# A change to a kernel

A Trainium2 kernel in Tile. Each change is traced through the code before it is run; then its result is given, and at the end why.

## The reference

~~~python
import math
import jax
import jax.numpy as jnp
from jax import lax
import numpy as np
D_MODEL = 1024
BATCH = 1
SEQ = 2048
DEPTH = 1
HEAD_DIM = 64
A_Q_HEADS = 8
A_KV_HEADS = 2
A_WINDOW = 128
B_GROUPS = ((128, 1), (512, 4), (2048, 16))
B_HEADS_PER_GROUP = 8
A_WIDTH = A_Q_HEADS * HEAD_DIM
B_WIDTH = B_HEADS_PER_GROUP * HEAD_DIM
N_BRANCHES = 2
N_BUCKETS = 32
MAX_DISTANCE = 1024
REL_HEADS = A_Q_HEADS + len(B_GROUPS) * B_HEADS_PER_GROUP
PROJ_SIZES = (A_WIDTH, A_KV_HEADS * HEAD_DIM, A_KV_HEADS * HEAD_DIM,
              len(B_GROUPS) * B_WIDTH, len(B_GROUPS) * B_WIDTH, len(B_GROUPS) * B_WIDTH,
              A_WIDTH, B_WIDTH, N_BRANCHES * D_MODEL)
IN_WIDTH = sum(PROJ_SIZES)
EPS = 1e-6
NEG_INF = -1e30
kernel_name = "hybrid_gated_window_dilated_attention_block"
def rms_norm(x, gain):
    xf = x.astype(jnp.float32)
    y = xf * lax.rsqrt(jnp.mean(xf * xf, axis=-1, keepdims=True) + EPS)
    return (y * gain.astype(jnp.float32)).astype(x.dtype)
def t5_bucket(rel):
    half = N_BUCKETS // 2
    max_exact = half // 2
    ret = (rel > 0).astype(jnp.int32) * half
    n = jnp.abs(rel)
    nf = jnp.maximum(n, max_exact).astype(jnp.float32)
    large = max_exact + (jnp.log(nf / max_exact) / math.log(MAX_DISTANCE / max_exact)
                         * (half - max_exact)).astype(jnp.int32)
    large = jnp.minimum(large, half - 1)
    return ret + jnp.where(n < max_exact, n, large)
def banded_attention(q, k, v, half_window, stride, bias_table, sink):
    bsz, L, H, dh = q.shape
    KV = k.shape[2]
    G = H // KV
    blk = half_window
    nb = -(-L // blk)
    Lp = nb * blk
    pad = Lp - L
    qb = jnp.pad(q, ((0, 0), (0, pad), (0, 0), (0, 0))).reshape(bsz, nb, blk, KV, G, dh)
    def windows(t):
        tp = jnp.pad(t, ((0, 0), (blk, blk + pad), (0, 0), (0, 0))).reshape(bsz, nb + 2, blk, KV, dh)
        return jnp.concatenate([tp[:, :-2], tp[:, 1:-1], tp[:, 2:]], axis=2)
    kw = windows(k)
    vw = windows(v)
    scores = jnp.einsum('bnqkgd,bnmkd->bkgnqm', qb, kw).astype(jnp.float32)
    qi = jnp.arange(blk)
    mi = jnp.arange(3 * blk)
    rel = mi[None, :] - blk - qi[:, None]
    bias = bias_table[t5_bucket(rel * stride)]
    bias = bias.transpose(2, 0, 1).reshape(KV, G, 1, blk, 3 * blk).astype(jnp.float32)
    blocks = jnp.arange(nb)[:, None, None] * blk
    qpos = blocks + qi[None, :, None]
    kpos = blocks - blk + mi[None, None, :]
    valid = (kpos >= 0) & (kpos < L) & (jnp.abs(kpos - qpos) <= half_window)
    logits = jnp.where(valid, scores + bias, NEG_INF)
    lse = jax.nn.logsumexp(logits, axis=-1)
    if sink is not None:
        lse = jnp.logaddexp(lse, sink.astype(jnp.float32).reshape(KV, G, 1, 1))
    probs = jnp.exp(logits - lse[..., None])
    out = jnp.einsum('bkgnqm,bnmkd->bnqkgd', probs.astype(v.dtype), vw)
    out = out.reshape(bsz, Lp, H, dh)[:, :L]
    lse = lse.transpose(0, 3, 4, 1, 2).reshape(bsz, Lp, H)[:, :L]
    return out, lse
def dilated_group(q, k, v, window, dilation, bias_table):
    bsz, S, H, dh = q.shape
    L = S // dilation
    def to_sub(t):
        return t.reshape(bsz, L, dilation, H, dh).transpose(0, 2, 1, 3, 4).reshape(bsz * dilation, L, H, dh)
    out, lse = banded_attention(to_sub(q), to_sub(k), to_sub(v), window // (2 * dilation),
                                dilation, bias_table, None)
    out = out.reshape(bsz, dilation, L, H, dh).transpose(0, 2, 1, 3, 4).reshape(bsz, S, H, dh)
    lse = lse.reshape(bsz, dilation, L, H).transpose(0, 2, 1, 3).reshape(bsz, S, H)
    return out, lse
def head_rms_norm(t, gain):
    return rms_norm(t, gain)
def setup_inputs(seed: int = 0) -> dict:
    key = jax.random.key(seed)
    ks = jax.random.split(key, 16)
    f32 = jnp.float32
    x = jax.random.normal(ks[0], (BATCH, SEQ, D_MODEL), f32)
    norm_gain = 1.0 + 0.02 * jax.random.normal(ks[1], (DEPTH, D_MODEL), f32)
    w_in = jax.random.normal(ks[2], (DEPTH, D_MODEL, IN_WIDTH), f32) * D_MODEL ** -0.5
    q_norm_a = 1.0 + 0.02 * jax.random.normal(ks[3], (DEPTH, HEAD_DIM), f32)
    k_norm_a = 1.0 + 0.02 * jax.random.normal(ks[4], (DEPTH, HEAD_DIM), f32)
    q_norm_b = 1.0 + 0.02 * jax.random.normal(ks[5], (DEPTH, HEAD_DIM), f32)
    k_norm_b = 1.0 + 0.02 * jax.random.normal(ks[6], (DEPTH, HEAD_DIM), f32)
    sink_a = 0.5 * jax.random.normal(ks[7], (DEPTH, A_Q_HEADS), f32)
    rel_bias = 0.5 * jax.random.normal(ks[8], (N_BUCKETS, REL_HEADS), f32)
    w_branch_a = jax.random.normal(ks[9], (DEPTH, A_WIDTH, D_MODEL), f32) * A_WIDTH ** -0.5
    w_branch_b = jax.random.normal(ks[10], (DEPTH, B_WIDTH, D_MODEL), f32) * B_WIDTH ** -0.5
    b_merge = 0.1 * jax.random.normal(ks[11], (DEPTH, N_BRANCHES, D_MODEL), f32)
    w_out = jax.random.normal(ks[12], (DEPTH, D_MODEL, D_MODEL), f32) * D_MODEL ** -0.5
    return {"x": x, "norm_gain": norm_gain, "w_in": w_in, "q_norm_a": q_norm_a,
            "k_norm_a": k_norm_a, "q_norm_b": q_norm_b, "k_norm_b": k_norm_b,
            "sink_a": sink_a, "rel_bias": rel_bias, "w_branch_a": w_branch_a,
            "w_branch_b": w_branch_b, "b_merge": b_merge, "w_out": w_out}
def reference(x, norm_gain, w_in, q_norm_a, k_norm_a, q_norm_b, k_norm_b, sink_a,
              rel_bias, w_branch_a, w_branch_b, b_merge, w_out):
    bsz, S, D = x.shape
    n_groups = len(B_GROUPS)
    scale = HEAD_DIM ** -0.5
    split_idx = [int(i) for i in np.cumsum(PROJ_SIZES)[:-1]]
    for layer in range(DEPTH):
        h = rms_norm(x, norm_gain[layer])
        proj = h @ w_in[layer]
        qa, ka, va, qb, kb, vb, ga, gb, mg = jnp.split(proj, split_idx, axis=-1)
        qa = head_rms_norm(qa.reshape(bsz, S, A_Q_HEADS, HEAD_DIM), q_norm_a[layer]) * scale
        ka = head_rms_norm(ka.reshape(bsz, S, A_KV_HEADS, HEAD_DIM), k_norm_a[layer])
        va = va.reshape(bsz, S, A_KV_HEADS, HEAD_DIM)
        ya, _ = banded_attention(qa, ka, va, A_WINDOW, 1, rel_bias[:, :A_Q_HEADS], sink_a[layer])
        ya = ya.reshape(bsz, S, A_WIDTH) * jax.nn.silu(ga)
        qb = head_rms_norm(qb.reshape(bsz, S, n_groups, B_HEADS_PER_GROUP, HEAD_DIM), q_norm_b[layer]) * scale
        kb = head_rms_norm(kb.reshape(bsz, S, n_groups, B_HEADS_PER_GROUP, HEAD_DIM), k_norm_b[layer])
        vb = vb.reshape(bsz, S, n_groups, B_HEADS_PER_GROUP, HEAD_DIM)
        outs = []
        lses = []
        for g, (window, dilation) in enumerate(B_GROUPS):
            c0 = A_Q_HEADS + g * B_HEADS_PER_GROUP
            o, l = dilated_group(qb[:, :, g], kb[:, :, g], vb[:, :, g], window, dilation,
                                 rel_bias[:, c0:c0 + B_HEADS_PER_GROUP])
            outs.append(o)
            lses.append(l)
        alpha = jax.nn.softmax(jnp.stack(lses, axis=0), axis=0)
        yb = jnp.sum(alpha[..., None].astype(x.dtype) * jnp.stack(outs, axis=0), axis=0)
        yb = yb.reshape(bsz, S, B_WIDTH) * jax.nn.silu(gb)
        br_a = ya @ w_branch_a[layer]
        br_b = yb @ w_branch_b[layer]
        gates = jax.nn.sigmoid(mg.reshape(bsz, S, N_BRANCHES, D).astype(jnp.float32)
                               + b_merge[layer].astype(jnp.float32)).astype(x.dtype)
        merged = gates[:, :, 0] * br_a + gates[:, :, 1] * br_b
        x = x + merged @ w_out[layer]
    return x
_drawn_inputs = setup_inputs
def setup_inputs(seed=0):
    import zlib
    import numpy as np
    out = dict(_drawn_inputs(seed))
    spreads = {}
    factors = {'norm_gain': 8.0,
     'q_norm_a': 8.0,
     'k_norm_a': 8.0,
     'q_norm_b': 8.0,
     'k_norm_b': 8.0,
     'sink_a': 8.0,
     'rel_bias': 3.027,
     'b_merge': 8.0}
    for name, (base, spread) in spreads.items():
        noise = np.random.default_rng([zlib.crc32(name.encode()), seed]).standard_normal(out[name].shape)
        drawn = base * np.exp(spread * noise) if base else spread * noise
        out[name] = jnp.asarray(drawn.astype(out[name].dtype))
    for name, factor in factors.items():
        out[name] = (out[name] * factor).astype(out[name].dtype)
    return out
~~~

## The kernel

This version passes the check below. Parts that the changes do not touch are left out, as marked.

~~~python
from contextlib import ExitStack
import heapq
import numpy as np
import concourse.bass as bass
import concourse.tile as tile
from concourse import mybir
from concourse.masks import make_identity
F32 = mybir.dt.float32
F16 = mybir.dt.float16
I32 = mybir.dt.int32
AF = mybir.ActivationFunctionType
OP = mybir.AluOpType
# ... lines 13 to 15 left out
S = 2048
D = 1024
NT = S // 128
NCH = D // 128
# ... lines 20 to 26 left out
SE = S + 256
NG = 12
def unit_order():
    us = [("A", 0, 0)]
    for p in range(4):
        us.append(("B", p, 1))
        if p == 0:
            us.append(("A", 1, 0))
        us.append(("B", p, 2))
        us.append(("B", p, 0))
    return us
UNITS = unit_order()
NU = len(UNITS)
# ... lines 40 to 46 left out
A_MERGE = (0.085, 0.224, 0.51, 0.59, 1.398, 0.699)
B_MERGE = (-0.037, 0.133, 0.333, 0.507, 0.665, 0.991)
Y_PART = (-0.02, 0.571, 0.797, 0.981, 1.031)
GATE = (-0.062, 0.084, 0.255)
W_STEP = (0.1, 0.6, 1.9, 0.445, 4.186, 0.117, 0.301)
W_MAX = (3.542, 3.596)
G_PREP = (5.907,)
# ... lines 54 to 62 stand in the diff
X_G = (7.5, 15.282, 45.87)
X_GP = (2.1, 5.694, 7.094, 7.694, 8.894, 10.194)
X_GS = 6.5
X_W = (14.0, 38.0, 48.0, 1.1, 4.8, 5.2, 6.3, 0.6, 50.255)
X_TH = (0.8, 2.173, 3.5)
XT_BUFS = 14
KQ_BUFS = 6
# ... lines 70 to 73 left out
def block_kernel(tc, x, w_units, w_gate, w_mrg, w_out, w_bra, w_brk, gain, qkg, sink, bias_a, bias_b, b_merge, out):
    nc = tc.nc
    V = nc.vector
    A = nc.scalar
    G = nc.gpsimd
    T = nc.tensor
    es = ExitStack()
    cst = es.enter_context(tc.tile_pool(name="cst", bufs=1))
    xs = ExitStack()
    xp = xs.enter_context(tc.tile_pool(name="xp", bufs=1, side="right"))
    wps = ExitStack()
    wp = wps.enter_context(tc.tile_pool(name="wp", bufs=2, side="right"))
    sm = es.enter_context(tc.tile_pool(name="sm", bufs=4))
    us = es.enter_context(tc.tile_pool(name="us", bufs=1))
# ... lines 88 to 92 left out
    dr = es.enter_context(tc.tile_pool(name="dr", bufs=1, space=DRAM))
# ... lines 94 to 98 left out
    XH = xp.tile([128, NCH, SE], F16, name="XH")
    XL = xp.tile([128, NCH, SE], F16, name="XL")
# ... lines 101 to 117 left out
    def split_tiles(u):
        wfull[u] = [wp.tile([128, 3584], F16, name=f"w{k}") for k in "hl"]
        return [t[:, :3072].rearrange("p (a b) -> p a b", b=384) for t in wfull[u]]
    def w_load(u, parts=(0, 1, 2, 3)):
        if u not in wtiles:
            wtiles[u] = [raw_tile()]
        raw = wtiles[u][0]
        src, n = (w_units[u], 384) if u < NU else (w_mrg[u - NU], 256)
        for i in parts:
            nc.sync.dma_start(out=raw[:, 2 * i:2 * i + 2, :n], in_=src[:, 2 * i:2 * i + 2, :])
# ... lines 128 to 148 left out
    def w_square(u, i):
        raw = wtiles[u][0]
# ... lines 151 to 153 left out
        c = slice(2 * i, 2 * i + 2)
        A.activation(wtiles[u][2][:, c, :n], raw[:, c, :n], AF.Square, accum_out=wtiles[u][3][:, i:i + 1])
    def w_sum(u):
        ps = norm_sum(wtiles[u][3][:])
        if ps is None:
            return False
        wtiles[u][3] = ps
    def w_pow(u):
        raw, wh, wl, ps = wtiles[u]
        s, inv = norm_pow(ps)
        wtiles[u] = [raw, s, inv, wh, wl]
    def w_hi(u, i):
        n = 384 if u < NU else 256
        raw, s, inv, wh, wl = wtiles[u]
        c = slice(2 * i, 2 * i + 2)
        A.activation(wh[:, c, :n], raw[:, c, :n], AF.Copy, scale=s[:])
    def w_lo(u, i):
        n = 384 if u < NU else 256
        raw, s, inv, wh, wl = wtiles[u]
        c = slice(2 * i, 2 * i + 2)
        V.scalar_tensor_tensor(wl[:, c, :n], raw[:, c, :n], s[:], wh[:, c, :n], OP.mult, OP.subtract)
# ... lines 175 to 186 left out
    def rs_guess(a, n):
        y = sm.tile([128, 10], F32, name="rs_y")
        A.activation(y[:, :n], a, AF.Ln)
        A.activation(y[:, :n], y[:, :n], AF.Exp, scale=-0.5)
# ... lines 191 to 203 left out
    zd = [dr.tile([2, S, 132], F32, name=f"zd{p}") for p in range(4)]
    ytd = dr.tile([8, 128, S], F32, name="ytd")
    gtd = [dr.tile([128, S], F32, name=f"gtd{c}") for c in range(2)]
    mgd = dr.tile([2, 8, 128, S], F32, name="mgd")
    ymx = us.tile([128, 32], F32, name="ymx")
    ys, yi = {}, {}
    main = ExitStack()
    gps = ExitStack()
    gp = gps.enter_context(tc.tile_pool(name="gp", bufs=1, side="right"))
    pj_p = main.enter_context(tc.tile_pool(name="pj", bufs=2, space=PSUM))
    s_p = main.enter_context(tc.tile_pool(name="sp", bufs=3, space=PSUM))
    pt_p = main.enter_context(tc.tile_pool(name="pt", bufs=1, space=PSUM))
    norm_bank = [lambda: pt_p.tile([128, 512], F32, name="pt")]
    pv_p = main.enter_context(tc.tile_pool(name="pv", bufs=2, space=PSUM))
    order = ExitStack()
    order.enter_context(tc.manual_schedule())
    def tproj(ps, wh, wl, c0, q, nch=NCH, XHt=XH, XLt=XL, ch0=0):
        for f in tproj_list(ps, wh, wl, c0, q, nch, XHt, XLt, ch0):
            f()
    def tproj_list(ps, wh, wl, c0, q, nch=NCH, XHt=XH, XLt=XL, ch0=0):
        n = 3 * nch
        ts = slice(512 * q, 512 * q + 512)
        out = []
        for ch in range(ch0, ch0 + nch):
            for w, xx in ((wh, XHt), (wh, XLt), (wl, XHt)):
                i = len(out)
                out.append(lambda w=w, xx=xx, ch=ch, i=i: T.matmul(
# ... lines 231 to 233 left out
    def g_load(c, raw=None):
        if raw is None:
            raw = sp0.tile([128, NCH, 128], F32, name="graw", bufs=2)[:]
        nc.sync.dma_start(out=raw, in_=w_gate[c])
        gw[c] = [raw]
    def g_square(c):
        gh = sp0.tile([128, NCH, 128], F16, name="gh", bufs=2)
        gl = sp0.tile([128, NCH, 128], F16, name="gl", bufs=2)
# ... lines 242 to 244 left out
    def g_sum(c):
        ps = norm_sum(gw[c][3][:], 1)
        if ps is None:
            return False
        gw[c][3] = ps
    def g_pow(c):
        raw, gh, gl, ps = gw[c]
# ... lines 252 to 254 left out
        gw[c] = (gh, gl, ih, raw, s)
    def g_hi(c):
        gh, gl, ih, raw, s = gw[c]
        A.activation(gh[:], raw, AF.Copy, scale=s[:])
    def g_lo(c):
        gh, gl, ih, raw, s = gw[c]
        V.scalar_tensor_tensor(gl[:], raw, s[:], gh[:], OP.mult, OP.subtract)
# ... lines 262 to 267 left out
    def gate_steps(ps, c, q, ih, m):
        th = []
        def tanh():
            th.append(gp.tile([128, 512], F32, name="yo", bufs=3))
            if m is None:
                A.activation(th[0][:], ps[:], AF.Tanh, scale=ih[:])
            else:
                i = 8 * (m % 2) + m // 2
                A.activation(th[0][:], ps[:], AF.Tanh, bias=bmh[:, i:i + 1], scale=ih[:])
        def gate():
            if m is None:
# ... lines 279 to 281 left out
        def store():
            d = gtd[c][:] if m is None else mgd[m % 2, m // 2]
            nc.sync.dma_start(out=d[:, 512 * q:512 * q + 512], in_=th[0][:])
            done.add(("gt", c, q))
        return tanh, gate, store
    heap, seq = [], [0]
    def at(t, f, *args):
        seq[0] += 1
        heapq.heappush(heap, (t, seq[0], f, args))
    now = [0.0]
    def until(t):
        while heap and heap[0][0] <= t:
            now[0], _, f, args = heapq.heappop(heap)
            f(*args)
    def chain(steps):
        steps = sorted(steps, key=lambda e: e[0])
        done = [0]
        def go(k):
            if done[0] < k or steps[k][1](*steps[k][2:]) is False:
# ... lines 301 to 303 left out
        for k, e in enumerate(steps):
            at(e[0], go, k)
    st = ExitStack()
    sp0 = st.enter_context(tc.tile_pool(name="sp0", bufs=1))
# ... lines 308 to 311 left out
    GT, ISIG, NSIG = [], [], []
# ... lines 313 to 326 left out
    def x_square(t):
# ... lines 328 to 330 left out
        jk = sp0.tile([128, D], F16, name="jk")
# ... lines 332 to 346 left out
    def gain_scale():
# ... lines 348 to 351 left out
        gp2.append(ucol())
        gi2.append(ucol())
# ... lines 354 to 360 left out
    def x_hi(t, h):
        A.activation(XH[:, 4 * h:4 * h + 4, 128 * t:128 * t + 128], xps[t, h][:], AF.Copy)
    def x_lo(t, h):
        ts = slice(128 * t, 128 * t + 128)
        V.tensor_tensor(XL[:, 4 * h:4 * h + 4, ts], xps[t, h][:], XH[:, 4 * h:4 * h + 4, ts], OP.subtract)
        done.add(("x", t, h))
    def x_again(t, X):
        G.tensor_copy(X[:, :, S + 128 * t:S + 128 * t + 128], X[:, :, 128 * t:128 * t + 128])
    def head_gain(b):
# ... lines 370 to 379 left out
        GT.append(g)
        ISIG.append(isig)
        NSIG.append(nsig)
# ... lines 383 to 393 left out
    for t in range(NT):
# ... lines 395 to 406 left out
        if t < 2:
            for k in range(2):
                at(ready_time(t) + 1.0 + 1.2 * k, x_again, t, (XH, XL)[k])
# ... lines 410 to 428 left out
    pos = 0
    for q in range(4):
        ready = ready_time(4 * q + 3) + .1
        pos = max(pos, ready)
        until(pos)
        assert all(("x", t, h) in done for t in range(4 * q, 4 * q + 4) for h in range(2))
        for c in range(2):
            mm, after = g_step(c, q)
            pos = stream(pos, 5.2, mm)
# ... lines 438 to 442 left out
    wk = main.enter_context(tc.tile_pool(name="wk", bufs=2, reuse_waits="tile"))
    bp = main.enter_context(tc.tile_pool(name="bp", bufs=1, reuse_waits="tile"))
    def xclass(X, g, r):
        return X[:].rearrange("p c (j d) -> p c d j", d=DIL[g])[:, :, r, :]
    class Unit:
# ... lines 448 to 474 left out
        def bias_load(self):
            big = self.u % 2 == 0
# ... lines 477 to 488 left out
    class Pair:
# ... lines 490 to 493 left out
        def matmuls(self, i):
# ... lines 495 to 497 left out
            for a, b, aligned in ((0, 128, True), (128, 384, False)) if un.shift else ((0, 384, True),):
                h, lo = subset(0, un.g, r, c, aligned), subset(1, un.g, r, c, aligned)
# ... lines 500 to 550 left out
        def scale(self):
# ... lines 552 to 560 left out
        def hi(self):
            n = 2 * self.nh
            self.q = self.rw[:, :n * HD].rearrange("p (s h e) -> p s h e", s=2, e=HD)
            A.activation(self.sp[:, :, :self.nh, 0, :], self.q, AF.Copy)
        def lo(self):
            sp, nh = self.sp, self.nh
            V.tensor_tensor(sp[:, :, :nh, 1, :], self.q, sp[:, :, :nh, 0, :], OP.subtract)
# ... lines 568 to 571 left out
        def turn(self):
            for i, s in enumerate(self.subsets):
                if self.un.shift and s[1] == 0:
                    kq = wk.tile([128, 6, 128], F16, name="kq0", bufs=3)
                else:
                    kq = wk.tile([128, 6, 128], F16, name="kq", bufs=KQ_BUFS)
                nc.sync.dma_start_transpose(out=kq[:], in_=self.sp[:, i].rearrange("p a b c -> p (a b c)"))
                self.un.kq[s] = kq
    class Item:
        def __init__(self, un, r, i, h0):
# ... lines 582 to 584 left out
            if un.kind == "A":
                cs = [c for c in (i - 1, i, i + 1) if 0 <= c < n]
                self.keys = [((0, c), 0, 128) for c in cs]
                self.b0 = 128 * (cs[0] - i + 1)
            elif n == 1:
                cs = [0]
                self.keys = [((r, 0), 0, 128)]
                self.b0 = 64
            else:
                cs = [i, (i + 1) % n]
                self.keys = [((r, i), 0 if i else 64, 128), ((r, (i + 1) % n), 0, 128 if i + 1 < n else 64)]
                self.b0 = self.p0 = 0 if i else 64
            self.segs = [(r, c) for c in cs]
            self.W = sum(b - a for _, a, b in self.keys)
            self.width = 128 * len(cs)
        def plan(self, s):
            un = self.un
            steps = (self.room, self.logits, self.maxima, self.exps, self.hi, self.lo, self.turn)
# ... lines 603 to 640 left out
        def maxima(self):
# ... lines 642 to 644 left out
            for j in range(2):
                V.tensor_tensor_reduce(out=self.pv[:, j, self.p0:self.p0 + W], in0=self.sv[j],
                                       in1=un.bias[:, self.h0 + j, self.b0:self.b0 + W],
                                       scale=ISIG[un.br][:], scalar=3.0e38, op0=OP.add, op1=OP.min,
                                       accum_out=self.stat(j))
        def exps(self):
            for j in range(2):
                v = self.pv[:, j, self.p0:self.p0 + self.W]
                A.activation(v, v, AF.Exp, bias=self.stat(j), scale=-1.0)
        def hi(self):
            n = 2 * len(self.segs)
            self.sp = wk.tile([128, 1536], F16, name="p2", bufs=3)[:, :256 * n]
            A.activation(self.sp[:, :128 * n], self.pr, AF.Copy, scale=PSC)
        def lo(self):
            n = 2 * len(self.segs)
            V.scalar_tensor_tensor(self.sp[:, 128 * n:], self.pr, PSC, self.sp[:, :128 * n], OP.mult, OP.subtract)
        def turn(self):
            n = 2 * len(self.segs)
            pt = wk.tile([128, 1536], F16, name="pt16", bufs=PT_BUFS)[:, :256 * n]
# ... lines 664 to 666 left out
        def values(self):
            un, n = self.un, len(self.segs)
            self.po = pv_p.tile([128, 2, 72], F32, name="pv")
            for j in range(2):
                vh = 0 if un.kind == "A" else j
                for k, (p, c0, w) in enumerate(((self.ph, 0, HD + 1), (self.ph, 66, HD), (self.pl, 0, HD + 1))):
                    for s, key in enumerate(self.segs):
# ... lines 674 to 683 left out
        def out(self, T0):
            un = self.un
            if un.kind == "A":
# ... lines 687 to 689 left out
                A.activation(un.t[q][:, b, self.h0:self.h0 + 2, 0:65], self.po[:, :, 0:65], AF.Copy)
                if b == 3 and self.h0 == 2:
                    a_merge(T0, un, un.t[q], q)
            elif un.g == 0:
                q, b = divmod(self.i, 2)
                A.activation(un.t[q][:, 0, b, :, 0:65], self.po[:, :, 0:65], AF.Copy)
                if b == 1:
                    b_merge_q(T0, un, un.t[q], q)
            else:
                A.activation(self.z[:, :, 0:65], self.po[:, :, 0:65], AF.Copy)
# ... lines 700 to 706 left out
    class YPart:
        def __init__(self, chunk, q, y):
            self.chunk, self.q, self.y = chunk, q, y
        def load(self):
# ... lines 711 to 715 left out
        def plan(self, t):
            steps = [(t + d, f) for d, f in zip(Y_PART, (self.load, self.turn, self.gate, self.top, self.store))]
# ... lines 718 to 727 left out
        def gate(self):
            held[0] = False
            if self.chunk > 1:
                A.activation(self.o[:], self.ps[:], AF.Copy)
# ... lines 732 to 739 left out
        def store(self):
            nc.sync.dma_start(out=ytd[self.chunk, :, 512 * self.q:512 * self.q + 512], in_=self.o[:])
# ... lines 742 to 745 left out
        def max2(self):
            ps = norm_sum(self.m[:], 1)
            if ps is None:
# ... lines 749 to 752 left out
    def a_merge(t, un, za, q):
# ... lines 754 to 758 left out
        def exponents():
            V.tensor_tensor(n2[:], nm, nsnk[:, 4 * j:4 * j + 4].unsqueeze(1).to_broadcast(sh), OP.min)
            V.tensor_tensor(e1[:], n2[:], nm, OP.subtract)
# ... lines 762 to 770 left out
        def product(c):
            y = wk.tile([128, 4, 2, HD], F32, name="ya")
            hs = slice(2 * c, 2 * c + 2)
# ... lines 774 to 779 left out
    def b_merge_q(t, un, zz, q):
# ... lines 781 to 789 left out
        def exponents():
            V.tensor_tensor(mn[:], nm[:, 0], nm[:, 1], OP.min)
            V.tensor_tensor(mn[:], mn[:], nm[:, 2], OP.min)
            V.tensor_tensor(e[:], mn[:].unsqueeze(1).to_broadcast([128, 3, 2, 2]), nm, OP.subtract)
# ... lines 794 to 806 left out
        def sums():
# ... lines 808 to 814 left out
        for d, f in zip(B_MERGE, (collect, exponents, exps, factors, products, sums)):
# ... lines 816 to 821 left out
    def piece_load(u, k):
        if k < 4:
            nc.sync.dma_start(out=pre[u][1], in_=w_bra[k])
        else:
            h, i = divmod(k - 4, 2)
            nc.sync.dma_start(out=pre[u][1].rearrange("p (a b) -> p a b", b=512), in_=w_out[h, :, 4 * i:4 * i + 4, :])
    def piece_square(u, k, half):
        v = pre[u][1][:, 1024 * half:1024 * half + 1024]
        A.activation(v, v, AF.Square, accum_out=psq[:, 2 * k + half:2 * k + half + 1])
    scales = {}
    def piece_sum():
        scales[0] = norm_sum(psq[:], 16)
        return scales[0] is not None
# ... lines 835 to 865 left out
    for q in range(4):
        for k in range(2):
            fill.setdefault(NPAIR + 2 * q + k, []).append((mg_step, 0, q, k))
    un, nxt = None, 0.0
    t = 0
    while t < NPAIR or heap or any(k >= t for k in fill):
        u, j = divmod(t, 8)
        steps = [(f, args) for f, *args in fill.pop(t, [])]
# ... lines 874 to 894 left out
        pos = t
        for share, f, i, args in streams:
            until(pos)
            if args is None:
# ... lines 899 to 901 left out
            for k, m in enumerate(mm):
                until(pos + share * k / len(mm))
                m()
            pos += share
            for k, a in enumerate(after):
                at(pos + GATE[k], a)
        until(t + .999)
        t += 1
    main.close()
    gps.close()
    PROD = (("A11", 0), ("S1", 2), ("A12", 1), ("S2", 0), ("S4", 2), ("S3", 0), ("A22", 0))
    MM, MM1 = 2.59, 1.335
    tl = ExitStack()
# ... lines 915 to 921 stand in the diff
    SH, SL = ([big(k)[:].rearrange("p (j c n) -> p j c n", j=4, c=4) for _ in range(2)] for k in "hl")
    t3s = ExitStack()
# ... lines 924 to 929 stand in the diff
        return t3p.tile([128, 512], F32, name="t4", bufs=3)
    def bank():
        return ps_p.tile([128, 512], F32, name="fps")
    (sb, ib), (so, io) = (scales[k] for k in "bo")
    ysg, yig, msc, bnd, i_o = (ucol() for _ in range(5))
    def y_scale():
# ... lines 936 to 950 left out
    def s_build(q, ch):
        a, b = slice(512 * q, 512 * q + 512), slice(1024 + 512 * q, 1536 + 512 * q)
        h11, l11, h12, l12 = XH[:, ch, a], XL[:, ch, a], XH[:, 4 + ch, a], XL[:, 4 + ch, a]
        h21, l21, h22, l22 = XH[:, ch, b], XL[:, ch, b], XH[:, 4 + ch, b], XL[:, 4 + ch, b]
        r = {}
        def split(j, s):
            A.activation(SH[q][:, j, ch, :], s, AF.Copy)
            V.tensor_tensor(SL[q][:, j, ch, :], s, SH[q][:, j, ch, :], OP.subtract)
        def new(k, a, b, op):
            r[k] = t3()
# ... lines 961 to 963 left out
        def hi(j, k):
            A.activation(SH[q][:, j, ch, :], r[k][:], AF.Copy)
        def lo(j, k):
            V.tensor_tensor(SL[q][:, j, ch, :], r[k][:], SH[q][:, j, ch, :], OP.subtract)
        return ((0, lambda: new(0, l21, l22, OP.add)), (1, lambda: new(1, h21, h22, OP.add)),
                (2, lambda: more(1, r[0][:], OP.add)), (2.1, lambda: hi(0, 1)),
                (3, lambda: new(5, l11, l21, OP.subtract)), (4, lambda: new(3, h11, h21, OP.subtract)),
                (5, lambda: more(3, r[5][:], OP.add)), (5.1, lambda: hi(2, 3)), (6, lambda: lo(0, 1)),
                (7, lambda: new(2, r[1][:], h11, OP.subtract)), (8, lambda: more(2, l11, OP.subtract)),
                (8.1, lambda: hi(1, 2)), (9, lambda: lo(2, 3)),
                (10, lambda: new(4, h12, r[2][:], OP.subtract)), (11, lambda: more(4, l12, OP.add)),
                (11.1, lambda: hi(3, 4)), (12, lambda: lo(1, 2)), (13, lambda: lo(3, 4)))
    SJ = {"S1": 0, "S2": 1, "S3": 2, "S4": 3}
    def xform(f, lo, ch, q):
        X = (XH, XL)[lo]
        if f[0] == "S":
            return (SH, SL)[lo][q][:, SJ[f], ch, :]
        c, t0 = ch + 4 * (f != "A11"), 512 * q + 1024 * (f == "A22")
        return X[:, c, t0:t0 + 512]
    def w_sums(b11, b12, b21, b22, like, tile):
        t = [like(tile()), b12] + [like(tile()) for _ in range(2)]
        def f1():
            V.tensor_tensor(t[0], b12, b11, OP.subtract)
        def f2():
            V.tensor_tensor(t[1], b22, b12, OP.subtract)
        def f3():
            V.tensor_tensor(t[2], t[1], b11, OP.add)
        def f4():
            V.tensor_tensor(t[3], b21, t[2], OP.subtract)
        return (b11, t[0], b21, t[2], b22, t[1], t[3]), (f1, f2, f3, f4)
    def forms(srcs, hi, lo, scale, i):
        A.activation(hi(i), srcs[i], AF.Copy, scale=scale)
    def w_ready(dc, b, n):
        u = NU + dc
        def square(i):
            raw = wtiles[u][0]
            if i == 0:
                wtiles[u].append(sm.tile([128, 4], F32, name="wsq"))
            A.activation(t2()[:].rearrange("p (c n) -> p c n", c=2), raw[:, 2 * i:2 * i + 2, :256], AF.Square,
                         accum_out=wtiles[u][1][:, i:i + 1])
        def total():
            wtiles[u].append(norm_sum(wtiles[u][1][:]))
        def power():
            raw, _, ps = wtiles[u]
            s, inv = norm_pow(ps)
            wtiles[u] = [raw, s, inv]
            wtiles[u, "im"] = im = ucol()
            V.tensor_scalar(im[:], inv[:], 0.5 / SX, gp2[0][:], OP.mult, OP.mult)
        at(b, w_load, u)
        for i in range(4):
            at(b + 6.8 + 1.3 * i, square, i)
        at(n, total)
        at(n + .6, power)
    def s_prep(dc, b):
        u = NU + dc
        r = []
        def split():
            raw, s, inv = wtiles[u]
            wtiles[u] += split_tiles(u)
            wh, wl = (w[:].rearrange("p (f c n) -> p f c n", f=7, c=4) for w in wfull[u])
            v = raw[:, :, :256]
            srcs, sums = w_sums(v[:, 0:4, 0:128], v[:, 0:4, 128:256], v[:, 4:8, 0:128], v[:, 4:8, 128:256],
                                lambda t: t[:].rearrange("p (c n) -> p c n", c=4), t4)
            wtiles[u, "forms"] = wh, wl
            r.extend((s, srcs, sums, wh, wl))
        def hi(i):
            s, srcs, _, wh, _ = r
            A.activation(wh[:, i], srcs[i], AF.Copy, scale=s[:])
        def lo(i):
            s, srcs, _, wh, wl = r
            V.scalar_tensor_tensor(wl[:, i], srcs[i], s[:], wh[:, i], OP.mult, OP.subtract)
        at(b, split)
        for i in range(4):
            at(b + .01 + 1.2 * i, lambda i=i: r[2][i]())
        for k, i in enumerate((0, 2, 4, 1, 5, 3, 6)):
            at(b + .3 + WS * k, hi, i)
            at(b + 1.1 + WS * k, lo, i)
    def std_prep(dc, b):
        u = NU + dc
        def part(i, k):
            if (u, "n") not in wtiles:
                wtiles[u, "n"] = 1
                wtiles[u] += split_tiles(u)
            (w_hi, w_lo)[k](u, i)
        for i in range(4):
            at(b + 1.2 * i, part, i, 0)
            at(b + 1.0 + 1.2 * i, part, i, 1)
    def m_store(t, k, dc, t0):
        nc.sync.dma_start(out=mgd[k, dc, :, t0:t0 + 512], in_=t)
    def m_gate(dst, src, dc, k, im, t0, d):
        at(now[0] + d, lambda: A.activation(dst, src, AF.Tanh, bias=bmh[:, 8 * k + dc:8 * k + dc + 1], scale=im[:]))
        at(now[0] + d + .8, lambda: A.activation(dst, dst, AF.Identity, bias=ones[:, 0:1]))
        at(now[0] + d + 1.3, m_store, dst, k, dc, t0)
    class Std:
        def __init__(self, dc, k, q):
            self.dc, self.k, self.q, self.n, self.mm_us = dc, k, q, 1, 5.18
        def mm(self, i):
            w = wtiles[NU + self.dc]
            self.ps = bank()
            return tproj_list(self.ps, w[3], w[4], 128 * self.k, self.q)
        def after(self, i):
            t = t2()
            m_gate(t[:], self.ps[:], self.dc, self.k, std_im(self.dc), 512 * self.q, .2)
    class Seven:
# ... lines 1068 to 1072 left out
        def after(self, i):
# ... lines 1074 to 1079 left out
                self.sum(0, b[1])
            elif i == 3:
                self.copy(1, b[0])
            elif i == 4:
                self.sum(1, b[2])
            elif i == 5:
                self.sum(2, b[0])
# ... lines 1087 to 1093 stand in the diff
            self.add(r, b)
            self.out(j, r, 1.0)
        def scale(self):
            return 1.0
        def add(self, r, b):
            at(now[0] + .2, lambda: V.tensor_tensor(r[:], b[:], r[:], OP.add))
    class GateS(Seven):
# ... lines 1101 to 1103 left out
        def matmuls(self, i, ps, fresh):
# ... lines 1105 to 1107 left out
            for ch in range(4):
                for w, lo in ((wh, 0), (wh, 1), (wl, 0)):
                    k = len(out)
                    out.append(lambda w=w, lo=lo, ch=ch, k=k: T.matmul(
                        ps[:], lhsT=w[:, i, ch, :], rhs=xform(f, lo, ch, self.q),
# ... lines 1113 to 1117 left out
        def last(self, b):
            t = t2()
            m_gate(t[:], b[:], self.dc, 0, wtiles[NU + self.dc, "im"], 512 * self.q + 1024, .2)
    class SiluS(GateS):
# ... lines 1122 to 1124 left out
        def scale(self):
            return wtiles[NU + self.dc, "im"][:]
        def add(self, r, b):
            at(now[0] + .2, lambda: V.scalar_tensor_tensor(r[:], b[:], self.scale(), r[:], OP.mult, OP.add))
        def silu(self, src, n, t0, d, own):
            im = wtiles[NU + self.dc, "im"]
            c, k = self.c0 + n, 4 * (self.c0 + n) + t0 // 512
            y, th = t2(), t2()
            g = th
            nc.sync.dma_start(out=y[:], in_=ytd[c, :, t0:t0 + 512])
            if own:
                at(now[0] + d, lambda: A.activation(th[:], src[:], AF.Tanh))
                at(now[0] + d + .8, lambda: V.scalar_tensor_tensor(src[:], th[:], 1.0, src[:], OP.add, OP.mult))
                at(now[0] + d + 1.6, lambda: G.tensor_tensor(y[:], src[:], y[:], OP.mult))
# ... lines 1139 to 1142 left out
            at(now[0] + d, lambda: A.activation(th[:], src[:], AF.Tanh, scale=im[:]))
            at(now[0] + d + .8, lambda: V.scalar_tensor_tensor(g[:], th[:], 1.0, src[:], OP.add, OP.mult))
# ... lines 1145 to 1152 left out
    pos = [0.0]
    def emit(g, i):
        until(pos[0])
        mm = g.mm(i)
        us = g.mm_us
        for k, m in enumerate(mm):
            until(pos[0] + us * k / len(mm))
            m()
        pos[0] += us
        until(pos[0])
# ... lines 1163 to 1265 stand in the diff
            for h in range(2):
                t0 = 128 * s + 1024 * h
                nc.sync.dma_start(out=y[h], in_=ytd[4 * k:4 * k + 4, :, t0:t0 + 128].rearrange("c p t -> p c t"))
        def sums(n):
            if n == 0:
                y = r[0]
                a11, a12, a21, a22 = y[0][:, 0:2], y[0][:, 2:4], y[1][:, 0:2], y[1][:, 2:4]
                u, v = (t2()[:].rearrange("p (s c n) -> p s c n", s=2, c=2) for _ in range(2))
                r[1] = (a11, u[:, 0], a12, u[:, 1], v[:, 1], v[:, 0], a22)
                r[2] = ((u[:, 0], a21, a22, OP.add), (u[:, 1], u[:, 0], a11, OP.subtract),
                        (v[:, 1], a12, u[:, 1], OP.subtract), (v[:, 0], a11, a21, OP.subtract))
            o, a, b, op = r[2][n]
            V.tensor_tensor(o, a, b, op)
        def hi(i):
            yf[s, k, i] = f = yp.tile([128, 2, 2, 128], F16, name=f"y{k}")
            A.activation(f[:, 0], r[1][i], AF.Copy, scale=ysg[:])
# ... lines 1282 to 1299 stand in the diff
    rt = ExitStack()
    rp = rt.enter_context(tc.tile_pool(name="rp", bufs=1, side="right", reuse_waits="tile"))
    WO = rp.tile([128, 7, 2, 4, 512], F16, name="WO")
    def wo_load(i):
        nc.sync.dma_start(out=WO[:, i], in_=wod[:, i])
    def g_tiles(s, k):
        for h in range(2):
            for d in range(2):
                gt[s, k, h, d] = t = rp.tile([128, 4, 128], F32, name="g", bufs=16)
                t0 = 128 * s + 1024 * h
                nc.sync.dma_start(out=t[:], in_=mgd[k, 4 * d:4 * d + 4, :, t0:t0 + 128].rearrange("c p t -> p c t"))
    class Branch(Seven):
# ... lines 1312 to 1314 left out
        def matmuls(self, i, ps, fresh):
            w, y = [wbf(self.k, x) for x in range(2)], yf[self.s, self.k, i]
            out = []
            for p in range(4):
                for c in range(2):
                    for wl, yl in ((0, 0), (0, 1), (1, 0)):
                        n = len(out)
                        out.append(lambda p=p, c=c, wl=wl, yl=yl, n=n: T.matmul(
# ... lines 1323 to 1342 left out
    def m_build(s, b):
        r = {}
        def sums(n):
            if n == 0:
                a11, a12, a21, a22 = (gt[s, 0, h, d][:] for h in range(2) for d in range(2))
                s1, s2, s3, s4_ = (gt[s, 1, h, d][:] for h in range(2) for d in range(2))
                r[1] = (a11, s1, a12, s2, s4_, s3, a22)
                r[2] = ((s1, a21, a22, OP.add), (s2, s1, a11, OP.subtract),
                        (s4_, a12, s2, OP.subtract), (s3, a11, a21, OP.subtract))
# ... lines 1352 to 1358 stand in the diff
            V.scalar_tensor_tensor(f[:, 1], r[1][i], msc[:], f[:, 0], OP.mult, OP.subtract)
        d = M_AT[min(max(s, 1), 7) if s in (0, 7) else 2]
        for n in range(4):
            at(b + d[0] + d[1] * n, sums, n)
        for n, i in enumerate(range(7)):
            at(b + d[2] + d[3] * n, hi, i)
            at(b + d[2] + 1.0 + d[3] * n, lo, i)
    class Out(Seven):
        n, mm_us = 7, MM
        def __init__(self, s):
            self.s, self.b, self.r, self.x = s, {}, {}, {}
        def load(self, hn):
            for h, n in hn:
                self.x[h, n] = t = rp.tile([128, 512], F32, name="xr", bufs=6)
                t0 = 128 * self.s + 1024 * h
                nc.sync.dma_start(out=t[:], in_=x[t0:t0 + 128, 512 * n:512 * n + 512])
        def matmuls(self, i, ps, fresh):
            m = mf[self.s, i]
            out = []
            for p in range(4):
                for ml, wl in ((0, 0), (0, 1), (1, 0)):
                    k = len(out)
                    out.append(lambda p=p, ml=ml, wl=wl, k=k: T.matmul(
# ... lines 1382 to 1384 left out
        def put(self, h, n, b, store=False):
            t = self.x[h, n]
            at(now[0] + .2, lambda: V.scalar_tensor_tensor(t[:], b[:], i_o[:], t[:], OP.mult, OP.add))
            if store:
# ... lines 1389 to 1391 left out
        def after(self, i):
            b = self.b
            for h, n, k, store in (((0, 0, 0, False),), ((1, 1, 2, False),), ((0, 0, 1, True),), ((0, 1, 0, False),),
                                   ((0, 1, 2, True),), ((1, 1, 0, True),), ((1, 0, 0, True),))[i]:
                self.put(h, n, b[k], store)
    g_tiles(0, 0)
    b0 = pos[0]
    outs = [Out(s) for s in range(8)]
    def AB(s):
        p = pos[0]
# ... lines 1402 to 1409 stand in the diff
        run(Branch(s, 1))
    AB(0)
    at(pos[0] + 9, outs[0].load, ((0, 0), (1, 1), (0, 1), (1, 0)))
    AB(1)
    for s in range(8):
        p = pos[0]
        if s < 6:
            at(p + .1, g_tiles, s + 2, 0)
# ... lines 1418 to 1426 stand in the diff
    pos[0] += .3
    flush()
    until(1e9)
    order.close()
    rt.close()
    tl.close()
    es.close()
def _t5_bucket(rel):
    half, exact = 16, 8
    n = np.abs(rel)
    nf = np.maximum(n, exact).astype(np.float64)
# ... lines 1438 to 1452 left out
def _layout(x, norm_gain, w_in, q_norm_a, k_norm_a, q_norm_b, k_norm_b, sink_a, rel_bias,
            w_branch_a, w_branch_b, b_merge, w_out):
# ... lines 1455 to 1462 left out
    w_brk = wb.reshape(2, 2, 2, 128, 1024)
    w_bra = wb.reshape(4, 128, 2048)
    wo = np.stack([_rows(w_out[0][:, 512 * h:512 * h + 512]) for h in range(2)])
# ... lines 1466 to 1473 left out
    return [x[0], w_units, w_gate, w_mrg, wo, w_bra, w_brk, norm_gain, qkg, sink_a, bias_a, bias_b, bm]
_INS = ["x", "w_units", "w_gate", "w_mrg", "w_out", "w_bra", "w_brk", "gain", "qkg", "sink", "bias_a", "bias_b", "b_merge"]
def kernel(**inputs):
# ... lines 1477 to 1480 left out
    for name, a in zip(_INS, _layout(**{k: np.asarray(v) for k, v in inputs.items()})):
        a = np.ascontiguousarray(a)
        arrays[f"in_{name}_dram"] = a
        args.append(nc.dram_tensor(f"in_{name}_dram", a.shape, mybir.dt.from_np(a.dtype), kind="ExternalInput").ap())
    args.append(nc.dram_tensor("out_0_dram", (S, D), F32, kind="ExternalOutput").ap())
# ... lines 1486 to 1488 left out
    return r.results[0]["out_0_dram"].reshape(1, S, D)
~~~

## The check

Each version is built for the chip and then run in the instruction-level simulator with its race detector on. The run must end, and the outputs must be finite and agree with the reference within bounds. A version can fail by a data race, a semaphore race, a deadlock, NaN or inf, wrong values, a read of memory that it has not written, or a refusal by the build. The simulator fills memory that was never written with NaN and refuses most reads of bytes that still belong to an earlier tile. Tile gives a tile its slot at its first write; tiles of one tag take their slots in the order in which the code first writes them, while other ready work may be reordered; a deadlock over slots is found when the kernel is built.

## Change 1, to the kernel above

~~~diff
--- before.py
+++ after.py
@@ -54,9 +54,9 @@
 N_PREP = (5.948, 6.756, 7.277)
 Y_MAX = (0.02, 0.445, 0.485)
 S_AT = (0.2, 44.0)
-P_AT, P_STEP, PS, Y_AT, WS = 100.0, 26.0, 2.2, 10.6, 2.0
+P_AT, P_STEP, PS, Y_AT, WS, WF = 100.0, 13.0, .9, 11.3, 2.0, 15.9
 Y_S = 4.0
-M_AT = {1: (2.6, 1.0, 5.0, 1.6), 2: (2.6, 1.0, 11.0, 3.0), 7: (2.6, .7, 3.5, 1.9)}
+M_AT = {1: (2.6, 1.0, 5.0, 1.6), 2: (2.6, 1.0, 6.5, 2.2), 7: (2.6, .7, 3.5, 1.9)}
 X_SQ = (5.098, 1.401, 9.651, 2.051)
 X_CH = (9.3, 2.65, 1.024, 0.955, 1.155, 1.305)
 X_ST = (1.3, 0.179)
@@ -915,7 +915,7 @@
     ps_p = tl.enter_context(tc.tile_pool(name="fps", bufs=8, space=PSUM, reuse_waits="tile"))
     held[1] = False
     norm_bank[0] = lambda: ps_p.tile([128, 512], F32, name="fps")
-    tp = tl.enter_context(tc.tile_pool(name="tp", bufs=9, reuse_waits="tile"))
+    tp = tl.enter_context(tc.tile_pool(name="tp", bufs=7, reuse_waits="tile"))
     sp4 = tl.enter_context(tc.tile_pool(name="sp4", bufs=2, reuse_waits="tile"))
     def big(k):
         return sp4.tile([128, 8192], F16, name=f"big{k}")
@@ -924,6 +924,8 @@
     t3p = t3s.enter_context(tc.tile_pool(name="t3p", bufs=7, reuse_waits="tile"))
     def t2():
         return tp.tile([128, 512], F32, name="t2")
+    def r2():
+        return tp.tile([128, 512], F32, name="r2", bufs=3)
     def t3():
         return t3p.tile([128, 512], F32, name="t3")
     def t4():
@@ -1087,7 +1089,7 @@
             else:
                 self.last(b[0])
         def copy(self, j, b):
-            self.r[j] = t2()
+            self.r[j] = r2() if j == 2 else t2()
             at(now[0] + .2, lambda: A.activation(self.r[j][:], b[:], AF.Copy, scale=self.scale()))
         def sum(self, j, b):
             r = self.r[j]
@@ -1163,103 +1165,114 @@
         now[0] = pos[0]
         g.after(i)
     pending = []
+    def late():
+        if pending:
+            emit(*pending.pop(0))
     def run(g):
         emit(g, 0)
-        if pending:
-            emit(pending.pop(), 6)
-        if g.n == 7:
-            for i in range(1, 6):
-                emit(g, i)
-            pending.append(g)
+        if g.n == 1:
+            late()
+            return
+        emit(g, 1)
+        late()
+        emit(g, 2)
+        emit(g, 3)
+        late()
+        emit(g, 4)
+        pending.extend(((g, 5), (g, 6)))
     def flush():
-        if pending:
-            emit(pending.pop(), 6)
+        while pending:
+            late()
     for q in range(2):
         for ch in range(4):
             for d, f in s_build(q, ch):
                 at(S_AT[q] + 8.8 * ch + .62 * d, f)
     SEQ = ((8, 0), (8, 1), (3, 0), (3, 1), (9, 0), (9, 1), (4, 0), (4, 1), (10, 0), (10, 1),
-           (5, 0), (6, 0), (5, 1), (6, 1))
+           (5, 0), (5, 1), (6, 0), (6, 1))
     GR = 18.13
     first = 16 * 5.18
     w_ready(2, .5, 21.0)
     std_prep(2, 23.0)
     ready = 31.0
     for dc, free in ((8, -2.3), (3, 0), (9, 2), (4, 4), (10, 6), (5, 8), (6, 10)):
-        b = max(first + GR * free + .3, ready + 22.0)
+        b = max(first + GR * free + (WF if free > 0 else .3), ready + 22.0)
         w_ready(dc, ready, b - 2.5)
         s_prep(dc, b)
         ready = b + 1.2 + 7 * WS
-    w_ready(7, max(ready, first + GR * 11), first + GR * 13 - 4.0)
-    std_prep(7, first + GR * 13 + .5)
+    w_ready(7, max(ready, first + GR * 11), first + GR * 12 + WF - 3.0)
+    std_prep(7, first + GR * 12 + WF)
     ym = []
     at(first + GR * Y_AT, lambda: ym.append(y_scale()))
     at(first + GR * Y_AT + 4, lambda: ym.append(norm_sum(ym[0][:], 1)))
     at(first + GR * Y_AT + 5, lambda: y_scales(ym[1]))
     wbd = dr.tile([2, 2, 128, 7168], F16, name="wbd")
     wod = dr.tile([128, 7, 2, 4, 512], F16, name="wod")
-    def piece(j, b):
-        raw = []
+    def piece(j, m, b):
+        raw, r = [], []
         k, c = divmod(j, 2)
+        sc = sb if j < 4 else so
+        PO = (0, 2, 4, 1, 5, 3, 6)
+        def tile():
+            return t3p.tile([128, 256], F32, name="pc", bufs=7)
         def load():
             for h in range(2):
                 for n in range(2):
-                    t = t3()
-                    cs = slice(512 * n, 512 * n + 512)
-                    src = w_brk[k, h, c, :, cs] if j < 4 else w_out[n, :, 4 * h + j - 4, :]
+                    t = tile()
+                    cs = slice(512 * n + 256 * m, 512 * n + 256 * m + 256)
+                    src = w_brk[k, h, c, :, cs] if j < 4 else w_out[n, :, 4 * h + j - 4, 256 * m:256 * m + 256]
                     nc.sync.dma_start(out=t[:], in_=src)
                     raw.append(t[:])
-        r = []
         def sums():
-            r.append(w_sums(*raw, lambda t: t[:], t3))
-        PO = (0, 2, 4, 1, 5, 3, 6)
+            r.append(w_sums(*raw, lambda t: t[:], tile))
         def place(x, i):
-            n = 2 * (PO.index(i) % 4)
-            return (XH, XL)[x][:, n:n + 2, S:SE]
-        def two(v):
-            return v.rearrange("p (a b) -> p a b", b=256)
-        sc = sb if j < 4 else so
+            return (XH, XL)[x][:, (PO.index(i) + 7 * (2 * j + m)) % 8, S:SE]
+        def store(x, i):
+            o = 1024 * i + 512 * c + 256 * m
+            d = wbd[k, x, :, o:o + 256] if j < 4 else wod[:, i, x, j - 4, 256 * m:256 * m + 256]
+            nc.sync.dma_start(out=d, in_=place(x, i))
         def hi(i):
-            A.activation(place(0, i), two(r[0][0][i]), AF.Copy, scale=sc[:])
+            A.activation(place(0, i), r[0][0][i], AF.Copy, scale=sc[:])
             store(0, i)
         def lo(i):
-            V.scalar_tensor_tensor(place(1, i), two(r[0][0][i]), sc[:], place(0, i), OP.mult, OP.subtract)
+            V.scalar_tensor_tensor(place(1, i), r[0][0][i], sc[:], place(0, i), OP.mult, OP.subtract)
             at(now[0] + .1, store, 1, i)
-        def store(x, i):
-            d = wbd[k, x, :, 1024 * i + 512 * c:1024 * i + 512 * c + 512] if j < 4 else wod[:, i, x, j - 4, :]
-            nc.sync.dma_start(out=two(d), in_=place(x, i))
-        at(b, load)
-        at(b + 6, sums)
+        at(b - 5.0, load)
+        at(b, sums)
         for f in range(4):
-            at(b + 6.01 + 1.2 * f, lambda f=f: r[0][1][f]())
+            at(b + .01 + .8 * f, lambda f=f: r[0][1][f]())
         for n, i in enumerate(PO):
-            at(b + 6.3 + PS * n, hi, i)
-            at(b + 7.5 + PS * n, lo, i)
-    for j in range(8):
-        piece(j, P_AT + P_STEP * j)
+            at(b + .9 + PS * n, hi, i)
+            at(b + 1.9 + PS * n, lo, i)
+    for j in range(16):
+        piece(j // 2, j % 2, P_AT + P_STEP * j)
     WB = [None, None]
     def wbf(k, x):
         return WB[k][x][:, :7168].rearrange("p (f c m n) -> p f c m n", f=7, c=2, m=4)
     def wb_load(k):
-        WB[k] = [big(x) for x in "hl"]
+        if WB[k] is None:
+            WB[k] = [big(x) for x in "hl"]
         for a, b in ((0, 4), (4, 7)):
             for x in range(2):
                 nc.sync.dma_start(out=WB[k][x][:, 1024 * a:1024 * b], in_=wbd[k, x, :, 1024 * a:1024 * b])
-    at(first + GR * 12 + .2, wb_load, 0)
+    at(first + GR * 13 + 8.5, wb_load, 0)
     for dc in (1, 2):
         for q in range(4):
             for k in range(2):
                 run(Std(dc, k, q))
+    until(pos[0])
+    t3s.close()
+    t3s = ExitStack()
+    t3p = t3s.enter_context(tc.tile_pool(name="t3q", bufs=1, reuse_waits="tile"))
     for dc, q in SEQ:
         run(GateS(dc, q) if dc < 8 else SiluS(dc - 8, q))
-    emit(Std(7, 0, 0), 0)
-    flush()
+    run(Std(7, 0, 0))
+    run(Std(7, 1, 0))
     until(pos[0])
     t3s.close()
     yp = tl.enter_context(tc.tile_pool(name="yp", bufs=8, reuse_waits="tile"))
-    wb_load(1)
+    WB[1] = [big(x) for x in "hl"]
     yf, gt, mf = {}, {}, {}
-    def y_build(s, k, b):
+    def y_build(s, k, b, b0=None):
         r = {}
         def load():
             r[0] = y = [WB[k][h][:, 7168:].bitcast(F32).rearrange("p (c t) -> p c t", c=4) for h in range(2)]
@@ -1282,18 +1295,22 @@
         def lo(i):
             f = yf[s, k, i]
             V.scalar_tensor_tensor(f[:, 1], r[1][i], ysg[:], f[:, 0], OP.mult, OP.subtract)
-        at(b, load)
+        at(b if b0 is None else b0, load)
         for n in range(4):
             at(b + Y_S + .4 * n, sums, n)
         for n, i in enumerate((0, 1, 2, 3, 4, 5, 6)):
             at(b + Y_S + .9 + .7 * n, hi, i)
             at(b + Y_S + 1.7 + .7 * n, lo, i)
-    y_build(0, 0, pos[0] + 1.0)
-    y_build(0, 1, pos[0] + 10.0)
-    for q in range(4):
+    y_build(0, 0, pos[0])
+    y_build(0, 1, pos[0] + 8.0, pos[0] + .01)
+    until(pos[0] + .02)
+    wb_load(1)
+    p = pos[0]
+    for q in range(1, 4):
         for k in range(2):
-            if q or k:
-                run(Std(7, k, q))
+            run(Std(7, k, q))
+    y_build(1, 0, pos[0] + 6.0, p + 20.0)
+    y_build(1, 1, pos[0] + 14.0, p + 20.1)
     until(pos[0])
     wps.close()
     xs.close()
@@ -1352,7 +1369,7 @@
             o, a, b, op = r[2][n]
             V.tensor_tensor(o, a, b, op)
         def hi(i):
-            mf[s, i] = f = rp.tile([128, 2, 4, 128], F16, name="mf", bufs=9)
+            mf[s, i] = f = rp.tile([128, 2, 4, 128], F16, name="mf", bufs=8)
             A.activation(f[:, 0], r[1][i], AF.Copy, scale=msc[:])
         def lo(i):
             f = mf[s, i]
@@ -1402,8 +1419,6 @@
         at(p + (4.0 if s else 1.0), g_tiles, s, 1)
         if s == 0:
             at(p + 9, g_tiles, 1, 0)
-            y_build(1, 0, p + 6.0)
-            y_build(1, 1, p + 15.0)
             for i in range(7):
                 at(p + 2.0 + 5.5 * i, wo_load, i)
         run(Branch(s, 0))
@@ -1418,9 +1433,11 @@
             y_build(s + 2, 0, p + 5.0)
             y_build(s + 2, 1, p + 14.0)
         if s < 7:
-            d = 24.0 if s < 6 else 2.0
-            at(p + d, outs[s + 1].load, ((0, 0), (1, 1)))
-            at(p + (d if s < 6 else 15.5), outs[s + 1].load, ((0, 1), (1, 0)))
+            at(p + (24.0 if s < 6 else 2.0), outs[s + 1].load, ((0, 0), (1, 1)))
+            at(p + (31.0 if s < 6 else 15.5), outs[s + 1].load, ((0, 1),))
+            at(p + (31.1 if s < 6 else 28.0), outs[s + 1].load, ((1, 0),))
+        if s == 6:
+            flush()
         run(outs[s])
         if s < 6:
             AB(s + 2)
~~~

### Trace

1. Hunks in order.
 - Constants: `P_STEP` 13.0, `PS` .9, `Y_AT` 11.3, new `WF` 15.9, `M_AT[2]`.
 - Pool `tp`: 9 to 7 buffers, plus new tag `r2`, bufs 3.
 - `copy`: `self.r[2]` comes from `r2`.
 - `run`/`late`/`flush`: steps 5 and 6 of a seven-step group now sit between steps of the next group.
 - `SEQ` order and the prep times change.
 - `piece`: 16 half pieces, tag `pc`, eight places of 256 columns in XH/XL.
 - `t3p` is closed and reopened as `t3q`.
 - `WB[1]` is created before `y_build`; `wb_load` guards on None; `y_build` gets `b0`.
 - `y_build(1,*)` moves out of `AB`. `mf` bufs go 9 to 8; `outs` loads are retimed; `flush()` at s==6.

2. Pool swap. Could a stale `t3p` be used? `s_build` ends near 44+8.8*3+.62*13 = 78.5, and `s_prep(8)` runs at b = max(41.5, 53) = 53 and ends near 66.1. The swap follows `until(pos[0])` at 82.88. The next `t4` user is dc 3 at max(83.2, 68.2+22) = 90.2, and the first piece load is at 95. `t3` and `t4` read the rebound local `t3p`. Nothing straddles the close.

3. Pieces. `tile()` is taken 4 times in `load` and 3 in `w_sums`, against bufs=7. The last `lo` is at b+1.9+5.4 = b+7.3, and the next load at b+8, so every slot's last read is emitted before reuse. Places are `(idx+7*(2j+m))%8`, a [128,256] view; stores go to columns up to 6144+512+256+256 = 7168, and to `wod[:, i, x, j-4, 256m:...]`. Shapes match the [128,256] operands, and the halves cover exactly the old 512. The last piece ends at 295+7.3 plus its store, before `wb_load(0)` at 82.88+235.69+8.5 = 327.1. DRAM is written before it is read.

4. Weight slots, `wp` bufs 2. With MM 2.59, run n of `SEQ` (counted from 0, n at least 1) starts at first+18.13n-5.18. The previous group's step 6 ends 15.54 after that, at first+18.13n+10.36. `WF` 15.9 plus .3 falls after it. The chain `ready+22` drifts: b = 90.2, 135.0, 172.2, 209.4, 246.6, 283.8. For dc 6 the forms are hi 284.1+2k, and (6,0) starts at 295.26. Its form 3 (k=5) is finished at 294.9, and form 6 (k=6) at 296.9, well before step 6. `std_prep(7)` at 316.3 follows the last use of dc 5's tiles near 310.8. Reads follow their writes.

5. `big` slots. WB[0] takes SH[0]/SL[0]. Group (6,0) uses S3 at step 5, emitted in run (6,1) after two steps, ending at first+13*18.13+2.59; the load is at +8.5. WB[1] first gets written by the y load at pos+.01; (6,1) steps 5 and 6 were already emitted by the two `run(Std(7,...,0))` calls. `wb_load(1)` then sees non-None and fills columns 0:7168. The tail 7168: is y's, so the bytes are disjoint.

6. y tiles, bufs 8 per tag. Take P = `b0`, and assume Branch steps of MM1 1.335 (that class header is left out; 24 matmuls each suggest it). `y_build(1,0)` writes tile n at P+10.9+.7n and needs `yf[0,0,n-1]`; the furthest, step 5, is emitted by P+10.68 and needed at P+15.1. `y_build(1,1)` needs step 4 of Branch(0,1) by P+22.4, and step 5 by P+23.1; step 5 is emitted by P+20.0. Raw reloads at p+20 and p+20.1 come after the last `lo` of s=0, near p+17.9 from the same base. These close by counts.

7. `mf`, bufs 8: tile 7s+n needs tile 7s+n-8, i.e. `mf[s-1,n-1]`. The caller of `m_build` is left out; taking it at Branch(s,1)'s last step, s=1 has hi at 19.5+2.2n after the loop's p, and outs[0] step 5 is emitted by 20.9, needed at 32.7. Closed for middle s.

8. Does s=7 hold? `flush()` puts m_build(7) near p6+2.67, so hi(n) is at 6.17+1.9n. n=5 at 15.67 needs outs[6] step 4, emitted by 15.62: just after. n=6 at 17.57 needs `mf[6,5]`, whose reader, outs[6] step 5, is emitted in run(outs[7]) at 20.8. So ScalarE's write stands before its slot's reader in code order.

9. Is that a cycle? ScalarE waits for TensorE's step 5. TensorE first does outs[7] steps 0 and 1, which need `mf[7,0]` and `mf[7,1]`, written before 10. VectorE stalls at `lo` (18.57) behind hi(6); outs[7]'s first `put` at 18.41 is ahead of it. `Out.after` has only VectorE puts and stores, no ScalarE work, and step 5's own bank was last read by puts well before. With eight banks, no TensorE wait on anything after 18.57 shows in print. It is a stall, not a cycle, unless the builder demands releases in strict code order; ready work on other engines may go ahead.

10. `xr`, bufs 6, on the sync queue, where a blocked load would also block its releasing store. s=6: tile 30 at 15.5 needs outs[6] (0,0), put at step 2 near 10.6; tile 31 at 28.0 needs (1,1), put with a store at step 5, emitted by 23.4. The store's exact delay is left out. Middle s: the load at p+31.1 needs (1,1) of the prior Out, emitted by p+20.9. The split times keep the order.

11. `r2` and `t2`. `r[2]` can now span into the next group: two live, three buffers. `t2` keeps seven for r[0], r[1], silu and scratch; the copy steps are left out, so its peak cannot be counted. Tag order still gives waits, not wrong data.

12. y maxima: (10,1) step 6 ends at first+10GR+10.36; `y_scale` is at +23.6, 13 units later (before: about 8).

13. Space. First phase grows 2 KiB: `tp` 18 to 20. Last phase: `tp` +2, `mf` 8 tiles of 2 KiB, -2. Some tiles of the other pools are unprinted, so no total can be formed.

14. Nothing printed breaks an ordering or a shape. The riskiest new access is hi(7,6) into `mf[6,5]`'s slot, closed by `Out.after` using only `put` on VectorE, so TensorE reaches step 5. A pass is forecast, with a slot deadlock as the main alternative.

Verdict before the run: it passes the check (chance of passing: 66 in 100).

### Result

The version gave wrong values.

~~~text
output 0 (1, 2048, 1024): relative error 1.600e-01 (under 2e-2 is asked for); farthest at (0, 1935, 954): 62.88936233520508 for -95.3060302734375
~~~

## Trying a fix

The message puts the farthest error at row 1935, column 954. Rows 1920 to 2047 with columns 512 to 1023 are block (1, 1) of `Out(7)`, put from `b[0]` after step 5, at `now[0] + .2`. `PROD` sends steps 5 and 6 to bank 0. `run` separates them by other steps, but the new `flush` emits them back to back, so step 6's first of 12 matmuls, spaced 2.59/12 = .216, precedes that read. The put adds a piece of A22's product. The old `pos[0] += .3` now stands before step 5. `Branch(7, 1)`, flushed at s == 6, likely suffers likewise through `sum(2, b[0])`. A repair must put the read before step 6; a gap inside `flush` covers both calls.

~~~diff
--- before.py
+++ after.py
@@ -1183,4 +1183,5 @@
     def flush():
         while pending:
+            pos[0] += .3
             late()
     for q in range(2):
~~~

Step 6 now starts .3 after step 5's end, and `emit` first calls `until(pos[0])`, so the read at .2 is emitted before any matmul of step 6. At s == 6 the two gaps move step 6 and `outs[6]` together by .6, leaving `m_build(7)` and its readers in the same relation. Loads timed from `p` keep several units of margin. No tile or byte is added. A left-out timing or a second numeric fault remains possible. Chance of passing: 87 in 100.

The patched version passed the check.

The pass confirms that issuing the delayed reads after step 5 before step 6, in both flushes, cures the fault, though the patched version was not run on a chip. The change stays whole; only pauses in the planned issue order are added. The gap before step 5 is more than needed, and the remaining `pos[0] += .3` before the last `flush()` is now redundant. No run tested the two flushes apart, and parts of `Branch` are left out, so the `Branch(7, 1)` part stays likely. That `m_build(7)` moves with `outs[6]` also rests on its caller, which is left out.

## Why change 1 failed

Tile takes its dependencies from the order in which the code issues instructions, so the late read is still ordered and shows no race, and in this kernel it simply sees a larger sum. Before the change only step 6 stayed pending, and at the last `flush()` the `pos[0] += .3` let step 5's read go out before it. A chip would add the same piece of the product if step 6 carries no `first_mm` (its flags are not printed): the Trainium skill's PSUM page says such a matmul adds where `has_written` is set.

The trace in hindsight. Step 1's claim that steps 5 and 6 "now sit between steps of the next group" holds for `run` but is false for the loop in `flush`. No step visited steps 5 and 6 of one group issued back to back. Step 8 used `flush()` only for its length, and step 9 said "step 5's own bank was last read by puts well before", which looks at reads before step 5 and not at the read after it. It was assumed that `after` takes effect before the next write of the bank.

The second numbers in `PROD`, the (1, 1) entry of `Out.after` and the spacing of the matmuls were all in print, enough to settle the order.

Step 14's "Nothing printed breaks an ordering" is false. The slot deadlock kept as the alternative did not occur: the failing version built and ran. If `m_build(7)` is called after step 6 of `Branch(7, 1)`, as step 8 took it, the patched version moves it and `outs[6]` by the same amount, so `hi(7,6)` keeps its place before its slot's reader, and that version passed. That bears out step 9's reading that this is no cycle.

To carry over. When steps that accumulate into one PSUM bank are regrouped and the reads of partial sums are delayed by a timer, check every place where two such steps become adjacent, the draining loop included: each read must be issued before the first matmul of the next step that adds into that bank.
